# A change to a kernel

A Trainium2 kernel in raw Bass. Each change is traced through the code before it is run; then its result is given, and at the end why.

## The inputs

From the reference program:

~~~python
D_MODEL = 1024
BATCH = 1
SEQ = 1024
DEPTH = 1
DEC_BATCH = 1
DEC_SEQ = 512
PAST_LEN = 128
RWKV_HEAD = 64
RWKV_WIDTH = D_MODEL // 2
RWKV_HEADS = RWKV_WIDTH // RWKV_HEAD
DECAY_LORA = 64
ICLR_LORA = 64
GATE_LORA = 128
GN_EPS = 64e-5
MLA_HEADS = 8
QK_NOPE = 64
QK_ROPE = 32
V_HEAD = 64
Q_LORA = 768
KV_LORA = 256
ROPE_THETA = 10000.0
Q_BLOCK = 128
N_GROUPS = 4
EXPERTS_PER_GROUP = 8
N_EXPERTS = N_GROUPS * EXPERTS_PER_GROUP
TOP_K = 2
D_EXPERT = 256
MOE_BLOCK = 128
N_BRANCHES = 2
EPS = 1e-6
RWKV_COLS = 3 * RWKV_WIDTH + 2 * DECAY_LORA + 2 * ICLR_LORA + GATE_LORA
MLA_COLS = Q_LORA + KV_LORA + QK_ROPE
GATE_COLS = N_BRANCHES * D_MODEL
IN_COLS = RWKV_COLS + MLA_COLS + GATE_COLS
RWKV_SPLITS = (RWKV_WIDTH, 2 * RWKV_WIDTH, 3 * RWKV_WIDTH,
               3 * RWKV_WIDTH + DECAY_LORA, 3 * RWKV_WIDTH + 2 * DECAY_LORA,
               3 * RWKV_WIDTH + 2 * DECAY_LORA + ICLR_LORA,
               3 * RWKV_WIDTH + 2 * DECAY_LORA + 2 * ICLR_LORA)
~~~

The reference program's inputs, by name, type and shape:

~~~text
x_prompt: float32 [1, 1024, 1024]
x_sample: float32 [1, 512, 1024]
c_prompt: float32 [1, 1024]
c_sample: float32 [1, 1024]
w_ada: float32 [1, 1024, 6144]
b_ada: float32 [1, 6144]
norm1: float32 [1, 1024]
w_in: float32 [1, 1024, 5024]
shift_mu: float32 [1, 2, 1920]
decay_w0: float32 [1, 2, 512]
decay_up: float32 [1, 2, 64, 512]
iclr_a0: float32 [1, 2, 512]
iclr_up: float32 [1, 2, 64, 512]
gate_up: float32 [1, 128, 512]
k_k: float32 [1, 512]
k_a: float32 [1, 512]
r_k: float32 [1, 8, 64]
gn_w: float32 [1, 512]
gn_b: float32 [1, 512]
w_o_rwkv: float32 [1, 512, 1024]
q_a_norm: float32 [1, 768]
w_uq: float32 [1, 768, 768]
kv_a_norm: float32 [1, 256]
w_uk: float32 [1, 256, 512]
w_uv: float32 [1, 256, 512]
q_nope_norm: float32 [1, 64]
q_rope_norm: float32 [1, 32]
k_nope_norm: float32 [1, 64]
k_rope_norm: float32 [1, 32]
w_o_mla: float32 [1, 512, 1024]
b_merge: float32 [1, 2048]
w_out: float32 [1, 1024, 1024]
norm2: float32 [1, 1024]
w_rg: float32 [1, 1024, 4]
b_rg: float32 [1, 4]
w_re: float32 [1, 1024, 32]
b_re: float32 [1, 32]
w13: float32 [1, 32, 1024, 512]
w2: float32 [1, 32, 256, 1024]
~~~

## The kernel

This version passes the check below. Parts that the changes do not touch are left out, as marked.

~~~python
from contextlib import ExitStack
import numpy as np
import concourse.bass as bass
from concourse import mybir
ALU = mybir.AluOpType
ACT = mybir.ActivationFunctionType
AX = mybir.AxisListType
F32 = mybir.dt.float32
I32 = mybir.dt.int32
U32 = mybir.dt.uint32
F32R = mybir.dt.float32r
P = 128
# ... lines 13 to 15 left out
TOK = sum(SEQS)
TT = TOK // P
NB = 512
NT = TOK // NB
# ... lines 20 to 45 left out
class Scope:
# ... lines 47 to 53 left out
    def sb(self, name, shape, dt=F32):
        return self.ctx.enter_context(self.nc.sbuf_tensor(name, shape, dt))
    def ps(self, name, shape, dt=F32):
        return self.ctx.enter_context(self.nc.psum_tensor(name, shape, dt))
# ... lines 58 to 60 left out
def col(consts, name, k=0, n=None):
# ... lines 62 to 67 left out
def keep_busy(nc, consts, out, n):
    for _ in range(n):
        nc.tensor.matmul(out, consts["ident"][:], consts["p_end"][:].rearrange("p d f n -> p (d f n)"), start=True, stop=True)
# ... lines 71 to 81 left out
def modulation_and_norm(nc, dram, consts, h_hi, h_lo):
# ... lines 83 to 85 left out
    with ExitStack() as ctx:
# ... lines 87 to 138 left out
        def _(pool):
# ... lines 140 to 147 left out
            nc.gpsimd.tensor_tensor(first["low"][0][:], first["raw"][:, 0], first["high"][0][:].bitcast(F32), ALU.subtract).then_inc(first["split"][0], 1)
# ... lines 149 to 195 left out
        def _(act):
# ... lines 197 to 214 left out
            def high(t):
                act.wait_ge(m["h_act"], t + 1)
                act.wait_ge(m["h_dve"], t + 1)
                nc.scalar.copy(h_hi[:, :, toks(t)], h[:, t % 2]).then_inc(m["h_hi"], 1)
            def keep_parts(t):
# ... lines 220 to 222 left out
                nc.scalar.copy(parts[:, t % 2], ps_mod[:, t % 2]).then_inc(m["parts_kept"], 1)
# ... lines 224 to 240 left out
        def _(dve):
# ... lines 242 to 267 left out
            def low(t):
                dve.wait_ge(m["h_hi"], t + 1)
                V.tensor_tensor(h_lo[:, :, toks(t)], h[:, t % 2], h_hi[:, :, toks(t)].bitcast(F32), ALU.subtract).then_inc(m["h_lo"], 1)
# ... lines 271 to 300 left out
CH = 64
RF = 4
# ... lines 303 to 305 left out
def project_in_and_operands(nc, dram, consts, h_hi, h_lo):
    L, R = SEQS
    W = TOK + 1
    starts = (1, 513, L + 2)
    with ExitStack() as ctx:
# ... lines 311 to 337 left out
        ps = s.ps("ps_in", [P, 2, NT, NB])
# ... lines 339 to 402 left out
        def _(pool):
            def split(i, b):
# ... lines 405 to 409 left out
                nc.gpsimd.tensor_tensor(w_lo[b][:], w[:, b], w_hi[b][:].bitcast(F32), ALU.subtract).then_inc(w_split[b], 1)
# ... lines 411 to 415 left out
            def k_parts(t):
# ... lines 417 to 421 left out
                nc.gpsimd.tensor_tensor(k1[:], k, kka[:], ALU.subtract).then_inc(m["kd_parts"], 1)
# ... lines 423 to 443 left out
        def _(pe):
# ... lines 445 to 463 left out
            def spread_inverse(t):
                pe.wait_ge(m["inv_ready"], t + 1)
# ... lines 466 to 498 left out
        def _(act):
            def copy(i, b, n):
                c = 2 * i + b
                act.wait_ge(full[b][n], i + 1)
                if n == 0 and c >= 2:
                    act.wait_ge(mixed, c - 1)
                if shifted(c):
                    nc.scalar.copy(row[:, b, starts[n]:starts[n] + NB], ps[:, b, n]).then_inc(copied[b], 1)
                else:
                    g = c - N_SHIFTED
                    nc.scalar.activation(row[:, b, NB * n:NB * n + NB], ps[:, b, n], ACT.Tanh, bias=consts["half_merge"][:, g:g + 1], scale=0.5).then_inc(copied[b], 1)
            def store(c):
                act.wait_ge(mixed, c + 1)
                if shifted(c):
                    act.dma_start(dram["p_t"][c, :, 0:L], mix[:, 0:L]).then_inc(mix_stored, 16)
                    act.dma_start(dram["p_t"][c, :, L:TOK], mix[:, L + 1:W]).then_inc(mix_stored, 16)
# ... lines 515 to 558 left out
            for i in range(PAIRS):
# ... lines 560 to 568 left out
                copy(i, 0, 2)
                if t >= 0:
                    exponentials(t, 0)
                copy(i, 1, 0)
# ... lines 573 to 575 left out
                copy(i, 1, 1)
# ... lines 577 to 581 left out
                copy(i, 1, 2)
# ... lines 583 to 585 left out
        def _(dve):
            step = Chain(dve, own)
            prev, nxt = COLS["mu_prev"][0], COLS["mu_next"][0]
            def mix_rows(i, b):
# ... lines 590 to 593 left out
                if shifted(c):
                    step(nc.vector.tensor_scalar(mix[:], row[:, b, 1:1 + W], mu_c[:, c:c + 1], None, ALU.mult))
                    step(nc.vector.scalar_tensor_tensor(out=mix[:], in0=row[:, b, 0:W], scalar=consts["cols"][:, c + prev:c + prev + 1],
                                                        in1=mix[:], op0=ALU.mult, op1=ALU.add))
                    nc.vector.scalar_tensor_tensor(out=mix[:], in0=row[:, b, 2:2 + W], scalar=consts["cols"][:, c + nxt:c + nxt + 1],
# ... lines 599 to 601 left out
            def inverse_norm(t):
                dve.wait_ge(m["sqrt_ready"], t + 1)
                step(nc.vector.tensor_scalar(inv8[0:2 * RF], inv8[0:2 * RF], 1e-12, None, ALU.max))
                nc.vector.reciprocal(inv8[0:2 * RF], inv8[0:2 * RF]).then_inc(m["inv_ready"], 1)
# ... lines 606 to 611 left out
            def exponents(t, d):
# ... lines 613 to 617 left out
                if d == 0:
# ... lines 619 to 621 left out
                    step(nc.vector.tensor_tensor(chunked(e_in[d][:]), chunked(cum[:]), total, ALU.subtract))
                    nc.vector.tensor_tensor(e_ex[d][:], e_in[d][:], th_w[d][:], ALU.subtract).then_inc(m["e_ready"], 1)
                else:
                    step(nc.vector.tensor_tensor_scan(flat(e_ex[d]), reset[:], flat(th_w[d]), 0.0, ALU.mult, ALU.add))
                    nc.vector.tensor_tensor(e_in[d][:], th_w[d][:], e_ex[d][:], ALU.subtract).then_inc(m["e_ready"], 1)
# ... lines 627 to 662 left out
HEADS = 8
BLK = 32
LEVELS = 5
def wkv_scan(nc, dram, consts):
    with ExitStack() as ctx:
        s = Scope(nc, ctx)
        H = HEADS
        N = TT
        RUNS = ((0, SEQS[0] // P), (SEQS[0] // P, TT))
        AR, BK, LB = 3, 3, 3
        mask = s.sb("tri_mask", [P, 2, 3, CH])
        lmask = s.sb("level_mask", [P, LEVELS, CH])
        ident32 = s.sb("ident_blocks", [P, BLK])
        blk = s.sb("block_selectors", [P, 4])
        ar = s.sb("wkv_alpha_rho", [P, AR, 2, RF, 4 * CH])
        bk = s.sb("wkv_beta_kappa", [P, BK, 2, RF, 4 * CH])
        v = s.sb("wkv_v", [P, 2, RF, P])
        uv = s.sb("wkv_uv", [P, 2, 2, 2, H, CH])
        bk_tok = s.sb("wkv_bk_tok", [P, 2, 4, RF, P])
        lbm = s.sb("wkv_lbm", [P, LB, 4, H, P])
        nt = s.sb("wkv_nt", [P, 2, 2 * H, CH])
# ... lines 684 to 690 stand in the diff
        pp = s.sb("wkv_p", [P, H, CH])
        s0 = s.sb("wkv_state_decayed", [P, 2, RF, CH])
        s1 = s.sb("wkv_state_decayed_twice", [P, 2, RF, CH])
# ... lines 694 to 704 stand in the diff
        ar_loaded = [s.sem(f"wkv_ar_loaded{b}") for b in range(AR)]
        bk_loaded = [s.sem(f"wkv_bk_loaded{b}") for b in range(BK)]
        v_loaded = s.sem("wkv_v_loaded")
        y_stored = [s.sem(f"wkv_y_stored{b}") for b in range(2)]
        block = ctx.enter_context(nc.Block())
        def where(i, d):
            first, end = RUNS[int(i >= RUNS[1][0])]
            return i if d == 0 else first + end - 1 - i
        def chunk(k, d):
            return k if d == 0 else 1 - k
        def half(g):
            return slice(64 * g, 64 * g + 64)
        def quad(c, b):
# ... lines 718 to 723 stand in the diff
            n, to = where(i + k, d), 1 - chunk(k, d)
            return consts["p_end"][:, d, f, 2 * n + to:2 * n + to + 1]
        heads = [(g, f) for f in range(RF) for g in range(2)]
        RUN_ENDS = (RUNS[0][1], RUNS[1][1])
        @block.sync
        def _(sp):
# ... lines 730 to 732 left out
            sp.dma_start(blk[:], dram["block_selectors"][:, :]).then_inc(m["consts_in"], 16)
            def load_ar(i):
                if i >= AR:
                    sp.wait_ge(m["start_full"], 2 * (i - AR) + 2)
                for d in range(2):
                    sp.dma_start(ar[:, i % AR, d], dram["wkv_in"][d, where(i, d), :, 0]).then_inc(ar_loaded[i % AR], 16)
            def load_bk(i):
                if i >= BK:
                    sp.wait_ge(m["bk_turned"], 2 * (i - BK) + 2)
                for d in range(2):
                    sp.dma_start(bk[:, i % BK, d], dram["wkv_in"][d, where(i, d), :, 1]).then_inc(bk_loaded[i % BK], 16)
# ... lines 744 to 750 left out
            def store(i, k):
                sp.wait_ge(m["y_kept"], 2 * i + k + 1)
                for d in range(2):
                    c = chunk(k, d)
                    sp.dma_start(dram["wkv_y"][d, where(i, d), half(c)], y[half(1 - c), k]).then_inc(y_stored[k], 16)
# ... lines 756 to 776 left out
        def _(pe):
            ident = consts["ident"][:]
            def products(i, d, c):
                n = 2 * d + c
                if n == 0:
                    pe.wait_ge(ar_loaded[i % AR], 32 * (i // AR) + 32)
                    pe.wait_ge(bk_loaded[i % BK], 32 * (i // BK) + 32)
                    if i >= 1:
                        pe.wait_ge(m["v_kept"], i)
                else:
# ... lines 787 to 793 stand in the diff
                pe.wait_ge(v_loaded, 64 * i + 64)
                if i >= 1:
                    pe.wait_ge(m["mv_kept"], 2 * i)
                else:
                    pe.wait_ge(m["lbm_ready"], 4)
                for d in range(2):
                    for f in range(RF):
                        mm = nc.tensor.transpose(G[:, d, P * f:P * f + P], v[:, d, f], ident)
                mm.then_inc(m["v_turned"], 1)
            def turn_bk(i, d):
# ... lines 804 to 809 left out
                for c in range(2):
                    for f in range(RF):
                        mm = nc.tensor.transpose(G[:, c, P * f:P * f + P], bk[:, i % BK, d, f, pair(c)], ident)
                mm.then_inc(m["bk_turned"], 1)
            def mask_v(i, k):
                if k == 0:
                    pe.wait_ge(m["bk_kept"], 2 * i + 2)
                    pe.wait_ge(m["v_kept"], i + 1)
                else:
                    pe.wait_ge(m["mv_kept"], 2 * i + 1)
                for g, f in heads:
# ... lines 821 to 843 stand in the diff
                for h in range(H):
# ... lines 845 to 860 stand in the diff
                pe.wait_ge(m["y_kept"], 2 * i + k)
                for n, (f, d) in enumerate((f, d) for f in range(RF) for d in range(2)):
                    c = chunk(k, d)
                    for g in range(2):
                        mm = nc.tensor.matmul(Q[:, g, d, CH * f:CH * f + CH], ar[half(g), i % AR, d, f, pair(c)], s0[half(g), c, f],
                                              start=(n == 0), stop=True, skip_group_check=True)
                mm.then_inc(m["start_full"], 1)
            def from_values(i, k):
                pe.wait_ge(m["inv_ready"], i + 1)
                pe.wait_ge(m["p_ready"], 2 * i + k + 1)
# ... lines 871 to 877 stand in the diff
                for f in range(RF):
                    for d in range(2):
                        c = chunk(k, d)
                        for g in range(2):
                            mm = nc.tensor.matmul(S[half(g), c, CH * f:CH * f + CH], bk_tok[:, i % 2, 2 * d + c, f, half(g)], uv[:, i % 2, c, d, 2 * f + g],
                                                  start=True, stop=True)
                mm.then_inc(m["s_full"], 1)
            def update_output(i, k):
# ... lines 886 to 892 stand in the diff
                if j < 0:
# ... lines 894 to 904 stand in the diff
                    idle(j, 24)
                    level_z(j + 1, 1)
                    dense(j)
                    idle(j, 3)
                if seq:
                    from_state(j, 0)
                    fill(j, 3)
                if inner:
                    level_xz(j + 1, 1)
                    dense(j)
                    idle(j, 3)
# ... lines 916 to 918 left out
                if inner:
                    turn_v(j + 1)
                    level_z(j + 1, 2)
                    idle(j, 3)
# ... lines 923 to 929 left out
                if inner:
                    level_xz(j + 1, 2)
                    dense(j)
                    idle(j, 3)
# ... lines 934 to 940 left out
                if inner:
                    level_z(j + 1, 3)
                    dense(j)
                    idle(j, 3)
# ... lines 945 to 949 left out
                if inner:
                    level_xz(j + 1, 3)
                    idle(j, 3)
                if seq:
                    update_state(j, 1)
                if inner:
# ... lines 956 to 958 left out
                    idle(j, 3)
                if seq:
                    update_output(j, 1)
                if inner:
# ... lines 963 to 965 left out
                    idle(j, 3)
# ... lines 967 to 969 left out
                    idle(j, 3)
                    mask_v(j + 1, 1)
                    cross_product(j + 1)
            fill(N - 1, 10)
        @block.scalar
        def _(act):
# ... lines 976 to 983 stand in the diff
                    act.wait_ge(m["y_full"], 2 * (i - 2) + 2)
                for c in range(2):
                    ins = nc.scalar.copy(uv[half(1 - c), i % 2, c].rearrange("p d h t -> p d (h t)"), G[half(1 - c)])
                ins.then_inc(m["v_kept"], 1)
            def keep_bk(i, d):
                act.wait_ge(m["bk_turned"], 2 * i + d + 1)
                if i >= 2:
                    act.wait_ge(m["s_full"], 2 * (i - 2) + 2)
                nc.scalar.copy(bk_tok[:, i % 2, 2 * d:2 * d + 2].rearrange("p c f t -> p c (f t)"), G[:]).then_inc(m["bk_kept"], 1)
            def keep_u(i, k):
                act.wait_ge(m["u_full"], 2 * i + k + 1)
                for d in range(2):
                    c = chunk(k, d)
                    ins = nc.scalar.mul(uv[half(c), i % 2, c, d], W[half(c)], -1.0)
                ins.then_inc(m["u_kept"], 1)
            def decay_again(i, k):
# ... lines 1000 to 1002 left out
                for d in range(2):
                    c = chunk(k, d)
                    for f in range(RF):
                        ins = nc.scalar.mul(s1[:, 1 - c, f], s0[:, c, f], decay(i, k, d, f))
                ins.then_inc(m["s1_ready"], 1)
            def keep_nt(i):
                act.wait_ge(m["lbm_ready"], 4 * i + 4)
                if i >= 2:
                    act.wait_ge(m["half_full"], i - 1)
                    act.wait_ge(m["lev_ready"], LEVELS * (i - 1))
                for c in range(2):
                    ins = nc.scalar.copy(nt[half(c), i % 2].rearrange("p (d h) t -> p d h t", d=2),
                                         lbm[half(c), i % LB].rearrange("p (d c) h t -> p d c h t", d=2)[:, :, c, :, CH * c:CH * c + CH])
                ins.then_inc(m["nt_ready"], 1)
            def keep_mv(i, k):
                act.wait_ge(m["mv_full"], 2 * i + k + 1)
                if i >= 1:
                    act.wait_ge(m["y_kept"], 2 * (i - 1) + k + 1)
# ... lines 1021 to 1046 stand in the diff
                    keep_mv(j + 1, 0)
                    keep_half(j + 1)
                    keep_mv(j + 1, 1)
        @block.gpsimd
        def _(pool):
            pool.wait_ge(m["consts_in"], 64)
            def level(i, l):
                if l == 0:
                    pool.wait_ge(m["nt_ready"], i + 1)
                    if i >= 1:
                        pool.wait_ge(m["xt_first"], i)
                elif i >= 1:
                    pool.wait_ge(m["z_full"], 4 * (i - 1) + l)
                nc.gpsimd.tensor_tensor(lev[:, l], nt[:, i % 2], lmask[:, l].unsqueeze(1).to_broadcast([P, 2 * H, CH]), ALU.mult).then_inc(m["lev_ready"], 1)
            def first_inverse(i):
                pool.wait_ge(m["lev_ready"], LEVELS * i + 1)
# ... lines 1063 to 1065 left out
                nc.gpsimd.tensor_tensor(xt[:, i % 2], ident32[:].unsqueeze(1).to_broadcast([P, 2 * H, BLK]), lev[:, 0, :, 0:BLK], ALU.subtract).then_inc(m["x1_part"], 1)
                pool.wait_ge(m["x1_part"], i + 1)
                nc.gpsimd.tensor_tensor(xt[:, i % 2], xt[:, i % 2], lev[:, 0, :, BLK:CH], ALU.subtract).then_inc(m["xt_first"], 1)
            def spread_blocks(i):
                pool.wait_ge(m["x_ready"], LEVELS * i + LEVELS)
                pool.wait_ge(m["u_full"], 2 * i)
                nc.gpsimd.tensor_scalar(inv[:, :, 0:BLK], xt[:, i % 2], blk[:, 0:1], None, ALU.mult)
                nc.gpsimd.tensor_scalar(inv[:, :, BLK:CH], xt[:, i % 2], blk[:, 1:2], None, ALU.mult).then_inc(m["inv_parts"], 1)
# ... lines 1074 to 1084 left out
        def _(dve):
            dve.wait_ge(m["consts_in"], 64)
            def mask_products(i, d, c):
                n = 2 * d + c
                dve.wait_ge(m["products"], 4 * i + n + 1)
                if i >= LB:
                    dve.wait_ge(m["y_full"], 2 * (i - LB) + 2)
                nc.vector.tensor_tensor(lbm[:, i % LB, n].rearrange("p h (a t) -> p h a t", a=2), G[:].rearrange("p b (f a t) -> p (b f) a t", f=RF, a=2),
                                        mask[:, d, c:c + 2].unsqueeze(1).to_broadcast([P, H, 2, CH]), ALU.mult).then_inc(m["lbm_ready"], 1)
            def turned(dst, src):
                flat = lambda a: a.rearrange("p h t -> p (h t)")
                return nc.vector.transpose(flat(dst), flat(src))
            def first_turn(i):
                dve.wait_ge(m["xt_first"], i + 1)
                if i >= 2:
                    dve.wait_ge(m["half_full"], i - 1)
# ... lines 1101 to 1107 stand in the diff
            def whole_inverse(i):
                dve.wait_ge(m["cross_full"], i + 1)
# ... lines 1110 to 1116 stand in the diff
                dve.wait_ge(m["mv_kept"], 2 * i + k + 1)
                dve.wait_ge(m["u_full"], 2 * i + k)
                for d in range(2):
                    c = chunk(k, d)
                    ins = nc.vector.tensor_tensor(pp[half(c)].rearrange("p (g f) t -> p g (f t)", g=2), Q[half(c), :, d],
                                                  mv[half(c), k, 1 - c].rearrange("p (g x) -> p g x", g=2), ALU.add)
                ins.then_inc(m["p_ready"], 1)
            def add_y(i, k):
# ... lines 1125 to 1127 left out
                for d in range(2):
                    c = 1 - chunk(k, d)
                    ins = nc.vector.tensor_tensor(y[half(c), k].rearrange("p (f g t) -> p g f t", f=RF, g=2), Q[half(c), :, d].rearrange("p g (f t) -> p g f t", f=RF),
                                                  mv[half(c), k, c].rearrange("p (g f t) -> p g f t", g=2, f=RF), ALU.add)
# ... lines 1132 to 1183 left out
NOPE, ROPE = 64, 32
# ... lines 1185 to 1192 left out
def mla_project(nc, dram, consts):
    with ExitStack() as ctx:
# ... lines 1195 to 1226 left out
        ps_q = s.ps("ps_q", [P, 2, 512])
        ps_kv = s.ps("ps_kv", [P, 2, 512])
        ps_st = s.ps("ps_stats", [P, 512])
        ps_kpe = s.ps("ps_k_pe_turned", [P, ROPE])
        ps_t = s.ps("ps_heads_turned", [HD, 2, 512])
# ... lines 1232 to 1364 left out
        def _(act):
# ... lines 1366 to 1370 left out
            def high_latents(t):
                if t >= 2:
                    act.wait_ge(m["kv_full"], t - 1)
                nc.scalar.copy(lat_hi[:, t % 2], latent(t)).then_inc(m["lat_high"], 1)
# ... lines 1375 to 1377 left out
            def keep_q(t):
# ... lines 1379 to 1385 left out
                nc.scalar.mul(two(raw[:, t % 2, 0:QW]), ps_q[:, :, 0:HQ], rstd_l[:, t % 2, 0:1]).then_inc(m["q_kept"], 1)
            def keep_kpe(t):
                act.wait_ge(m["kpe_turned"], t + 1)
                nc.scalar.activation(sq_kpe[:], ps_kpe[:], ACT.Square, accum_out=ss[:, t % 2, 3 * HEADS:3 * HEADS + 1])
                nc.scalar.copy(raw_kpe[:, t % 2], ps_kpe[:]).then_inc(m["kpe_kept"], 1)
            def keep_kv(t):
                act.wait_ge(m["kv_full"], t + 1)
                nc.scalar.activation(sq[:, QW:QW + 512], ps_kv[:, 0], ACT.Square, scale=rstd_l[:, t % 2, 1:2])
                nc.scalar.mul(raw[:, t % 2, QW:QW + 512], ps_kv[:, 0], rstd_l[:, t % 2, 1:2]).then_inc(m["k_kept"], 1)
                act.wait_ge(v_stored[t % 2], 16 * (t // 2))
                nc.scalar.mul(v_out[:, t % 2], ps_kv[:, 1], rstd_l[:, t % 2, 1:2]).then_inc(m["v_kept"], 1)
# ... lines 1397 to 1399 left out
            def keep_turned(t):
                for g in (0, 2):
# ... lines 1402 to 1404 left out
                    nc.scalar.mul(outq[:, t % 2, 4 * g:4 * g + 4].rearrange("d u t -> d (u t)"), ps_t[:, 0], gain[0:HD, g // 2:g // 2 + 1]).then_inc(m["out_act"], 1)
            high_latents(0)
            square_latents(0)
            for k in range(QF):
                act.wait_ge(wq_loaded[k], 16)
                nc.scalar.mul(wq[0][:, k], wq_raw[:, k], col(consts, "qa_norm", k, 1)).then_inc(m["wq_high"], 1)
            latent_root(0)
            for k in range(KVF):
                act.wait_ge(wk_loaded[k], 32)
                nc.scalar.mul(wk[0][:, k], wk_raw[:, k], col(consts, "kva_norm", k, 1)).then_inc(m["wk_high"], 1)
# ... lines 1415 to 1438 left out
        def _(pool):
            def rope_heads(t):
# ... lines 1441 to 1445 left out
                half = ROPE // 2
                for i, (first, n, sem) in enumerate(((0, HEADS, m["turning_q"]), (HEADS, 1, m["turning_k"]))):
# ... lines 1448 to 1451 left out
                    nc.gpsimd.tensor_tensor(b[:, :, half:ROPE], x[:, :, 0:half], sin[:, :, half:ROPE], ALU.mult).then_inc(sem, 1)
# ... lines 1453 to 1462 left out
        def _(dve):
            def low_latents(t):
# ... lines 1465 to 1467 left out
                nc.vector.tensor_tensor(lat_lo[:, t % 2], latent(t), lat_hi[:, t % 2].bitcast(F32), ALU.subtract).then_inc(m["lat_low"], 1)
# ... lines 1469 to 1533 left out
            for k in range(QF):
                dve.wait_ge(m["wq_high"], k + 1)
                nc.vector.scalar_tensor_tensor(out=wq[1][:, k], in0=wq_raw[:, k], scalar=col(consts, "qa_norm", k, 1), in1=wq[0][:, k].bitcast(F32),
                                               op0=ALU.mult, op1=ALU.subtract).then_inc(m["wq_low"], 1)
            latent_var(0)
            for k in range(KVF):
                dve.wait_ge(m["wk_high"], k + 1)
                nc.vector.scalar_tensor_tensor(out=wk[1][:, k], in0=wk_raw[:, k], scalar=col(consts, "kva_norm", k, 1), in1=wk[0][:, k].bitcast(F32),
                                               op0=ALU.mult, op1=ALU.subtract).then_inc(m["wk_low"], 1)
# ... lines 1543 to 1571 left out
def attention(nc, dram, consts, om_t):
    with ExitStack() as ctx:
        s = Scope(nc, ctx)
        QT, RAW = 2, ATT_RAW
# ... lines 1576 to 1583 left out
        inv = s.sb("att_inverse", [P, 2, QT])
# ... lines 1585 to 1600 left out
        N, G = len(units), len(groups)
# ... lines 1602 to 1611 left out
        K, Q = 0, 1
        parts = [(0, h, kind, at) for h in range(2) for kind, at in ((K, half_0), (Q, half_0), (K, half_1))]
        split_at, needed = {}, {}
        for pair in range(PAIRS):
# ... lines 1616 to 1629 left out
        def _(sp):
            def load(i):
                pair, h, kind, at = parts[i]
                if i >= RAW:
                    sp.wait_ge(m["low"], i - RAW + 1)
                sp.dma_start(raw[:, i % RAW], dram["qk_t"][2 * pair + h + (HEADS if kind == K else 0), :, at]).then_inc(raw_in[i % RAW], 16)
            def load_v(pair):
                sp.dma_start(v[:, :, P * pair:P * pair + P], dram["v_mla"][:, :, P * pair:P * pair + P].rearrange("t p v -> p t v")).then_inc(v_loaded[pair], 16)
# ... lines 1638 to 1645 left out
        def _(pe):
            def scores(n):
                g, js, h = units[n]
                pair, t0, t, nk = groups[g]
# ... lines 1650 to 1674 left out
            def values(g, i):
                pair, t0, t, nk = groups[g]
                if g % len(rows) == 0 and i == 0:
                    pe.wait_ge(v_loaded[pair], 16)
# ... lines 1679 to 1701 left out
        def _(act):
            def split_high(i):
                pair, h, kind, at = parts[i]
                act.wait_ge(raw_in[i % RAW], 16 * (i // RAW) + 16)
                if pair > 0:
                    used = U0 // 2 if kind == Q and at == half_0 else UP if at == last else U0
                    act.wait_ge(m["s_full"], UP * (pair - 1) + used)
                nc.scalar.copy((k_hi, q_hi)[kind][:, h, at], raw[:, i % RAW]).then_inc(m["high"], 1)
            def exponentials(n):
                g, js, h = units[n]
                act.wait_ge(m["max_ready"], n + 1)
                if n >= 2:
                    act.wait_ge(m["t_full"], n - 1)
                    act.wait_ge(m["inv_ready"], n - 1)
# ... lines 1716 to 1723 left out
            def keep_turned(n):
# ... lines 1725 to 1729 left out
                nc.scalar.copy(prob_t[:, g % 2, h, 0:4, P * j:P * j + P], ps_t[:, 0].rearrange("p (c x) -> p c x", x=P)).then_inc(m["t_copied_act"], 1)
            def keep_spread(g):
# ... lines 1732 to 1734 left out
                nc.scalar.copy(spread[:, g % 2], ps_o[:, g % 2, 1]).then_inc(m["spread_kept"], 1)
# ... lines 1736 to 1748 left out
        def _(dve):
            def split_low(i):
                pair, h, kind, at = parts[i]
                dve.wait_ge(m["high"], i + 1)
                nc.vector.tensor_tensor((k_lo, q_lo)[kind][:, h, at], raw[:, i % RAW], (k_hi, q_hi)[kind][:, h, at].bitcast(F32),
                                        ALU.subtract).then_inc(m["low"], 1)
# ... lines 1755 to 1771 left out
            def inverse(n):
                js = units[n][1]
                dve.wait_ge(m["p_ready"], n + 1)
                nc.vector.reciprocal(inv[:, n % 2, 0:len(js)], total[:, n % 2, 0:len(js)]).then_inc(m["inv_ready"], 1)
            def widen(n):
                g, js, h = units[n]
                dve.wait_ge(m["inv_ready"], n + 1)
# ... lines 1779 to 1783 left out
            def keep_output(g):
                pair, t0, t, nk = groups[g]
                dve.wait_ge(m["spread_kept"], g + 1)
                nc.vector.tensor_tensor(om_t[:, pair, P * t:P * t + P * QT], ps_o[:, g % 2, 0], spread[:, g % 2], ALU.mult).then_inc(m["o_ready"], 1)
# ... lines 1788 to 1802 left out
EXPERTS, GROUPS, PER_GROUP = 32, 4, 8
ROUTER = GROUPS + EXPERTS
def finish_and_merge(nc, dram, consts, om_t, merged):
    with ExitStack() as ctx:
# ... lines 1807 to 1824 left out
        ps = s.ps("ps_branch", [P, 2, NB])
# ... lines 1826 to 1834 left out
        half = NT * DF
# ... lines 1836 to 1845 left out
        def _(sp):
# ... lines 1847 to 1851 left out
            def load_gate(u):
                a, df, n = units[u]
                if u >= GB:
# ... lines 1855 to 1857 left out
                    else:
                        sp.wait_ge(m["added"], v - half + 1)
# ... lines 1860 to 1961 left out
        def _(act):
            def om_high(n):
                nc.scalar.copy(src_hi[:, :, cols(n)], om_t[:, :, cols(n)]).then_inc(m["om_hi"], 1)
            def oa_high(n):
                act.wait_ge(m["oa"], (n + 1) * NB // PB)
                act.wait_ge(m["full"], half - NT + n + 1)
                nc.scalar.copy(src_hi[:, :, cols(n)], om_t[:, :, cols(n)]).then_inc(m["oa_hi"], 1)
            def w_high(w):
# ... lines 1970 to 1972 left out
                nc.scalar.copy(w_hi[:, w % 2], w_raw[:, w % RB]).then_inc(m["w_hi"], 1)
# ... lines 1974 to 1996 left out
        def _(dve):
            def om_low(n):
                dve.wait_ge(m["om_hi"], n + 1)
                nc.vector.tensor_tensor(src_lo[:, :, cols(n)], om_t[:, :, cols(n)], src_hi[:, :, cols(n)].bitcast(F32), ALU.subtract).then_inc(m["om_lo"], 1)
            def oa_low(n):
                dve.wait_ge(m["oa_hi"], n + 1)
                nc.vector.tensor_tensor(src_lo[:, :, cols(n)], om_t[:, :, cols(n)], src_hi[:, :, cols(n)].bitcast(F32), ALU.subtract).then_inc(m["oa_lo"], 1)
            def w_low(w):
                dve.wait_ge(m["w_hi"], w + 1)
                nc.vector.tensor_tensor(w_lo[:, w % 2], w_raw[:, w % RB], w_hi[:, w % 2].bitcast(F32), ALU.subtract).then_inc(m["w_lo"], 1)
            def gate_unit(u):
# ... lines 2008 to 2010 left out
                if a == 1:
                    nc.vector.tensor_tensor(merged[:, df, cols(n)], ps[:, u % 2], gate[:, u % GB], ALU.mult).then_inc(m["gated"], 1)
                else:
                    nc.vector.tensor_tensor(gate[:, u % GB], ps[:, u % 2], gate[:, u % GB], ALU.mult).then_inc(m["gated"], 1)
# ... lines 2015 to 2092 left out
    at, out = 0, {}
# ... lines 2094 to 2104 left out
def output_and_router(nc, dram, consts, merged, logits):
    G, E, T = GROUPS, EXPERTS, TT
    own = consts["routes"]
    with ExitStack() as ctx:
# ... lines 2109 to 2121 left out
        before, not_before = s.sb("before_high", [P, P], F32R), s.sb("not_before_high", [P, P], F32R)
# ... lines 2123 to 2130 left out
        ps = [s.ps(f"ps_out{b}", [P, 2, 512]) for b in range(2)]
# ... lines 2132 to 2197 left out
        def _(pe):
# ... lines 2199 to 2202 left out
            def half(t, n):
                for k in range(DF):
                    mm = part(t, n, k)
                return mm
# ... lines 2207 to 2242 left out
            for t in range(2, TT):
# ... lines 2244 to 2253 left out
                half(t, 1).then_inc(m["full"], 1)
# ... lines 2255 to 2267 left out
        def _(act):
            def stage_high(t):
                if t >= 2:
                    act.wait_ge(m["full"], t - 1)
                nc.scalar.copy(stage_hi[:, t % 2], tile(t)).then_inc(m["hi_ready"], 1)
            def copy_turned(t):
# ... lines 2274 to 2278 left out
                nc.scalar.copy(h2_t[:].rearrange("p (a k) t -> p a (k t)", a=2), ps_t[:]).then_inc(m["t_copied"], 1)
            stage_high(0)
            stage_high(1)
            for k in range(DF):
                act.wait_ge(w_loaded[k % 4], 16 * (k // 4) + 16)
                nc.scalar.copy(w_hi[:, k], w_now[:, k % 4]).then_inc(m["w_hi_ready"], 1)
# ... lines 2285 to 2300 left out
        def _(dve):
            def stage_low(t):
                dve.wait_ge(m["hi_ready"], t + 1)
                nc.vector.tensor_tensor(stage_lo[:, t % 2], tile(t), stage_hi[:, t % 2].bitcast(F32), ALU.subtract).then_inc(m["staged"], 1)
# ... lines 2305 to 2346 left out
            for k in range(DF):
                dve.wait_ge(m["w_hi_ready"], k + 1)
                nc.vector.tensor_tensor(w_lo[:, k], w_now[:, k % 4], w_hi[:, k].bitcast(F32), ALU.subtract).then_inc(m["w_split"], 1)
# ... lines 2350 to 2355 left out
            do(V.tensor_copy(before[:], table("before")))
            do(V.tensor_scalar(not_before[:], table("before"), -1.0, 1.0, ALU.mult, ALU.add))
# ... lines 2358 to 2398 left out
D_EXPERT = 256
# ... lines 2400 to 2411 left out
def route_and_experts(nc, dram, consts, merged, logits, weight):
    with ExitStack() as ctx:
        s = Scope(nc, ctx)
        G, E, T, F2, HK = GROUPS, EXPERTS, TT, D_EXPERT // P, DF // 2
        KT = TOP * T
# ... lines 2417 to 2453 left out
        shift, full, row, blk = (view(n, KT) for n in ("shift", "full", "row", "blk"))
# ... lines 2455 to 2457 left out
        xt = s.sb("xb_turned", [P, DF, P])
# ... lines 2459 to 2463 left out
        pair = lambda n: [s.sem(f"moe_{n}{b}") for b in range(2)]
# ... lines 2465 to 2471 left out
        def slot(t, b):
            if not isinstance(t, int):
                t = STATIC - 2 + b
            return (t - 1) % SLOTS if t > 0 else SLOTS
# ... lines 2476 to 2491 left out
        def _(sp):
            def load_w13(t, b, h, e, first=False):
# ... lines 2494 to 2502 left out
                sp.dma_start(at[:, ks(h)], src).then_inc(w13_in[slot(t, b)][h], 16)
# ... lines 2504 to 2594 left out
        def _(pe):
            def keep_busy(n):
                for _ in range(n):
                    nc.tensor.matmul(ps_xy[0][:, 0, 0:NTABLES], consts["ident"][:], consts["tables"][:], start=True, stop=True)
# ... lines 2599 to 2617 left out
            def into_hidden(t, b):
# ... lines 2619 to 2625 left out
                for h in range(2):
                    if plain:
                        pe.wait_ge(w13_in[slot(t, b)][h], slot_turn(t, b))
# ... lines 2629 to 2675 left out
        def _(act):
            nc.scalar.activation(g_exp, g_exp, ACT.Exp).then_inc(m["g_exp"], 1)
            nc.scalar.activation(ratio, ratio, ACT.Exp).then_inc(m["ratio"], 1)
            def rows_high(t, b):
# ... lines 2680 to 2686 left out
                nc.scalar.copy(out, ps_xy[b][:]).then_inc(m["x_hi"], 1)
            def weights_high(t, b, h):
                act.wait_ge(w13_in[slot(t, b)][h], slot_turn(t, b))
# ... lines 2690 to 2694 left out
                nc.scalar.copy(w_hi[:, ks(h)], w13_at[slot(t, b)][:, ks(h)]).then_inc(m["w_hi"], 1)
# ... lines 2696 to 2862 left out
def encoder(nc, dram):
    with ExitStack() as ctx:
        s = Scope(nc, ctx)
        consts = {
            "cols": s.sb("cols", [P, NCOLS]),
            "ident": s.sb("ident", [P, P]),
            "ones": s.sb("ones", [P, P]),
            "mod": s.sb("mod", [P, 6, 2, DF]),
            "scale1": s.sb("scale1", [P, 2, DF]),
# ... lines 2872 to 2876 left out
        with ExitStack() as inner:
            hs = Scope(nc, inner)
# ... lines 2879 to 2918 left out
def _tiles(w, width):
    K, M = w.shape
# ... lines 2921 to 2951 left out
def more_layouts(out, one):
# ... lines 2953 to 2974 left out
    inv = np.float32(1.0) / (np.float32(10000.0) ** (np.arange(0, ROPE, 2, dtype=np.float32) / np.float32(ROPE)))
# ... lines 2976 to 3009 left out
~~~

## The check

Each version is built for the chip and then run in the instruction-level simulator with its race detector on. The run must end, and the outputs must be finite and agree with the reference within bounds. A version can fail by a data race, a semaphore race, a deadlock, NaN or inf, wrong values, a read of memory that it has not written, or a refusal by the build. The simulator fills memory that was never written with NaN and refuses most reads of bytes that still belong to an earlier tile. The race detector takes semaphore waits and drains, with what follows from them, as order. Queue order serves between TensorE's matmuls and transposes, except in the row-tile case below; on another engine it does not order a compute instruction's write after an earlier compute instruction's read, whatever the distance. It also counts as data races, when nothing orders them, two engines on one PSUM bank and 32-partition quadrant, reads included; two matmuls from different row tiles of one tiling mode into one bank and quadrant; and two Pool instructions in which different Q7 cores both read or both write the same 16 partitions, the cores being counted from each operand's start partition. A wait on an engine's compute instruction covers its earlier compute instructions. Most reads of SBUF or PSUM bytes last written under another tensor's name are refused, padding included.

## Change 1, to the kernel above

~~~diff
--- before.py
+++ after.py
@@ -684,7 +684,8 @@
         lev = s.sb("wkv_levels", [P, LEVELS, 2 * H, CH])
         x = s.sb("wkv_x", [P, 2, 2 * H, BLK])
         xt = s.sb("wkv_xt", [P, 2, 2 * H, BLK])
-        z = s.sb("wkv_z", [P, 2 * H, CH])
+        z = s.sb("wkv_z", [P, 2, H, CH])
+        xt_over = s.sb("wkv_xt_over", [P, H, BLK])
         half_inv = s.sb("wkv_half_inverse", [P, 2 * H, BLK])
         inv = s.sb("wkv_inverse", [P, 2 * H, CH])
         mv = s.sb("wkv_mv", [P, 2, 2, H * CH])
@@ -694,11 +695,12 @@
         y = s.sb("wkv_y_tile", [P, 2, H * CH])
         Q = s.ps("ps_wkv_q", [P, 2, 2, RF * CH])
         W = s.ps("ps_wkv_w", [P, H, CH])
+        crossed = W[:].rearrange("p h t -> p (h t)").rearrange("p (d h t) -> p d h t", d=2, t=BLK)
         S = s.ps("ps_wkv_s", [P, 2, RF * CH])
-        LV = s.ps("ps_wkv_levels", [P, 2, 2 * H, BLK])
+        LV = s.ps("ps_wkv_levels", [P, 2, 2, H, BLK])
         G = s.ps("ps_wkv_g", [P, 2, 512])
         names = ("consts_in", "v_turned", "v_kept", "bk_turned", "bk_kept", "products", "lbm_ready", "nt_ready",
-                 "mv_full", "mv_kept", "lev_ready", "x_ready", "xt_ready", "x1_part", "xt_first",
+                 "mv_full", "mv_kept", "lev_ready", "x_ready", "xt_ready", "xt_over", "x1_part", "xt_first",
                  "z_full", "z_kept", "xz_full", "half_full", "half_kept", "cross_full", "inv_parts", "inv_ready",
                  "start_full", "p_ready", "u_full", "u_kept", "s_full", "y_full", "y_kept", "s1_ready", "s0_ready")
         m = {n: s.sem("wkv_" + n) for n in names}
@@ -718,6 +720,11 @@
             return slice(64 * c + 32 * b, 64 * c + 32 * b + 32)
         def hh(g, f):
             return g * RF + f
+        def slot(c, g, f):
+            return (g ^ c) * RF + f
+        def by_side(a):
+            return a.rearrange("p (d b f) t -> p d b (f t)", d=2, b=2)
+        level_tiles = [(d, f, c, b) for d in range(2) for f in range(RF) for c, b in ((0, 0), (1, 1), (0, 1), (1, 0))]
         def pair(c):
             return slice(2 * CH * c, 2 * CH * c + 2 * CH)
         def decay(i, k, d, f):
@@ -787,7 +794,7 @@
                     pe.wait_ge(m["lbm_ready"], 4 * i + n)
                 for f in range(RF):
                     for g in range(2):
-                        mm = nc.tensor.matmul(G[:, g, P * f:P * f + P], bk[half(g), i % BK, d, f, pair(c)], ar[half(g), i % AR, d, f, pair(c)],
+                        mm = nc.tensor.matmul(G[:, g ^ c, P * f:P * f + P], bk[half(g), i % BK, d, f, pair(c)], ar[half(g), i % AR, d, f, pair(c)],
                                               start=True, stop=True)
                 mm.then_inc(m["products"], 1)
             def turn_v(i):
@@ -821,23 +828,24 @@
                     for d in range(2):
                         c = chunk(k, d)
                         r = 1 - c
-                        mm = nc.tensor.matmul(G[:, r, CH * hh(g, f):CH * hh(g, f) + CH], lbm[half(r), i % LB, 2 * d + c, hh(g, f)],
+                        mm = nc.tensor.matmul(G[:, r, CH * hh(g, f):CH * hh(g, f) + CH], lbm[half(r), i % LB, 2 * d + c, slot(c, g, f)],
                                               uv[half(r), i % 2, c, d, 2 * f + g], start=True, stop=True)
                 mm.then_inc(m["mv_full"], 1)
             def level_z(i, l):
                 pe.wait_ge(m["lev_ready"], LEVELS * i + l + 1)
                 pe.wait_ge(m["x_ready"], LEVELS * i + l)
-                for h in range(2 * H):
-                    for c in range(2):
-                        mm = nc.tensor.matmul(LV[half(c), 0, h], lev[half(c), l, h], x[half(c), i % 2, h], start=True, stop=True)
+                for d, f, c, b in level_tiles:
+                    h = H * d + RF * b + f
+                    mm = nc.tensor.matmul(LV[half(b), c, 0, RF * d + f], lev[half(c), l, h], x[half(c), i % 2, h], start=True, stop=True)
                 mm.then_inc(m["z_full"], 1)
             def level_xz(i, l):
                 pe.wait_ge(m["z_kept"], 4 * i + l)
                 if l == 1 and i >= 1:
                     pe.wait_ge(m["inv_ready"], i)
-                for h in range(2 * H):
-                    for c in range(2):
-                        mm = nc.tensor.matmul(LV[half(c), 1, h], z[half(c), h], xt[half(c), i % 2, h], start=True, stop=True)
+                pe.wait_ge(m["xt_over"], 4 * i + l)
+                for d, f, c, b in level_tiles:
+                    right = xt[half(c), i % 2, H * d + RF * b + f] if b == c else xt_over[half(b), RF * d + f]
+                    mm = nc.tensor.matmul(LV[half(c), b, 1, RF * d + f], z[half(b), c, RF * d + f], right, start=True, stop=True)
                 mm.then_inc(m["xz_full"], 1)
             def half_product(i):
                 pe.wait_ge(m["x_ready"], LEVELS * i + LEVELS)
@@ -845,16 +853,18 @@
                     for d in range(2):
                         for c in range(2):
                             a, b = quad(c, d), quad(c, 1 - d)
-                            mm = nc.tensor.matmul(LV[b, 0, H * d + h], nt[a, i % 2, H * d + h, BLK * (1 - d):BLK * (1 - d) + BLK], x[a, i % 2, H * d + h],
+                            mm = nc.tensor.matmul(LV[b, d, 1, h], nt[a, i % 2, H * d + h, BLK * (1 - d):BLK * (1 - d) + BLK], x[a, i % 2, H * d + h],
                                                   start=True, stop=True)
                 mm.then_inc(m["half_full"], 1)
             def cross_product(i):
                 pe.wait_ge(m["half_kept"], i + 1)
+                if i >= 1:
+                    pe.wait_ge(m["u_kept"], 2 * i)
                 for h in range(H):
                     for d in range(2):
                         for c in range(2):
                             a, b = quad(c, d), quad(c, 1 - d)
-                            mm = nc.tensor.matmul(LV[a, 1, H * d + h], half_inv[b, H * d + h], xt[b, i % 2, H * d + h], start=True, stop=True)
+                            mm = nc.tensor.matmul(crossed[a, d, h], half_inv[b, H * d + h], xt[b, i % 2, H * d + h], start=True, stop=True)
                 mm.then_inc(m["cross_full"], 1)
             def from_state(i, k):
                 pe.wait_ge(m["s0_ready"], 2 * i + k + 1)
@@ -871,7 +881,7 @@
                 for g, f in heads:
                     for d in range(2):
                         c = chunk(k, d)
-                        mm = nc.tensor.matmul(W[half(c), 2 * f + g], inv[half(c), H * d + hh(g, f)], pp[half(c), hh(g, f)], start=True, stop=True)
+                        mm = nc.tensor.matmul(W[half(c), 2 * f + g], inv[half(c), H * d + slot(c, g, f)], pp[half(c), hh(g, f)], start=True, stop=True)
                 mm.then_inc(m["u_full"], 1)
             def update_state(i, k):
                 pe.wait_ge(m["u_kept"], 2 * i + k + 1)
@@ -886,7 +896,7 @@
                 for g, f in heads:
                     for d in range(2):
                         c = chunk(k, d)
-                        mm = nc.tensor.matmul(Q[half(1 - c), g, d, CH * f:CH * f + CH], lbm[half(c), i % LB, 2 * d + c, hh(g, f), CH - CH * c:2 * CH - CH * c],
+                        mm = nc.tensor.matmul(Q[half(1 - c), g, d, CH * f:CH * f + CH], lbm[half(c), i % LB, 2 * d + c, slot(c, g, f), CH - CH * c:2 * CH - CH * c],
                                               uv[half(c), i % 2, c, d, 2 * f + g], start=False, stop=True, skip_group_check=True)
                 mm.then_inc(m["y_full"], 1)
             def idle(j, n):
@@ -894,11 +904,13 @@
                     keep_busy(nc, consts, W[:].rearrange("p h t -> p (h t)")[:, 0:2 * RF * TOK // CH], n)
             def dense(j):
                 if j == N - 2:
+                    pe.wait_ge(m["inv_ready"], j + 1)
                     keep_busy(nc, consts, W[:].rearrange("p h t -> p (h t)")[:, 0:2 * RF * TOK // CH], 2)
             def fill(j, n):
                 if j == N - 1:
-                    keep_busy(nc, consts, LV[:, 0].rearrange("p h t -> p (h t)")[:, 0:2 * RF * TOK // CH], n)
-            idle(-2, 20)
+                    keep_busy(nc, consts, LV[:, 0, 0].rearrange("p h t -> p (h t)")[:, 0:2 * RF * TOK // CH], n)
+            for at in (0, H * CH // 3, H * CH - 2 * RF * TOK // CH):
+                keep_busy(nc, consts, W[:].rearrange("p h t -> p (h t)")[:, at:at + 2 * RF * TOK // CH], 7)
             for j in range(-2, N):
                 seq, inner, ahead = j >= 0, 0 <= j + 1 < N, j + 2 < N
                 if inner:
@@ -976,8 +988,18 @@
             act.wait_ge(m["consts_in"], 64)
             def keep_z(i, l):
                 act.wait_ge(m["z_full"], 4 * i + l)
-                nc.scalar.mul(z[:, :, 0:BLK], LV[:, 0], blk[:, 0:1])
-                nc.scalar.mul(z[:, :, BLK:CH], LV[:, 0], blk[:, 1:2]).then_inc(m["z_kept"], 1)
+                nc.scalar.mul(z[:, :, :, 0:BLK], LV[:, :, 0], blk[:, 0:1])
+                nc.scalar.mul(z[:, :, :, BLK:CH], LV[:, :, 0], blk[:, 1:2]).then_inc(m["z_kept"], 1)
+            def copy_over(i, l):
+                if l == 1:
+                    act.wait_ge(m["xt_first"], i + 1)
+                else:
+                    act.wait_ge(m["xt_ready"], 4 * i + l - 1)
+                if i >= 1 or l >= 2:
+                    act.wait_ge(m["xz_full"], 4 * i + l - 1)
+                for b in range(2):
+                    ins = nc.scalar.copy(xt_over[half(b)].rearrange("p (d f) t -> p d (f t)", d=2), by_side(xt[half(1 - b), i % 2])[:, :, b])
+                ins.then_inc(m["xt_over"], 1)
             def keep_v(i):
                 act.wait_ge(m["v_turned"], i + 1)
                 if i >= 2:
@@ -1021,26 +1043,30 @@
                 nc.scalar.copy(mv[:, k], G[:]).then_inc(m["mv_kept"], 1)
             def keep_half(i):
                 act.wait_ge(m["half_full"], i + 1)
-                nc.scalar.copy(half_inv[:], LV[:, 0]).then_inc(m["half_kept"], 1)
+                nc.scalar.copy(half_inv[:].rearrange("p (d h) t -> p d h t", d=2), LV[:, :, 1]).then_inc(m["half_kept"], 1)
             for j in range(-2, N):
                 seq, inner, ahead = j >= 0, 0 <= j + 1 < N, j + 2 < N
                 if inner:
+                    copy_over(j + 1, 1)
                     keep_z(j + 1, 1)
                 if seq:
                     decay_again(j, 0)
                     keep_u(j, 0)
                 if inner:
+                    copy_over(j + 1, 2)
                     keep_v(j + 1)
                     keep_z(j + 1, 2)
                 if seq:
                     decay_again(j, 1)
                 if inner:
+                    copy_over(j + 1, 3)
                     keep_z(j + 1, 3)
                 if seq:
                     keep_u(j, 1)
                 if ahead:
                     keep_nt(j + 2)
                 if inner:
+                    copy_over(j + 1, 4)
                     keep_bk(j + 1, 0)
                     keep_z(j + 1, 4)
                     keep_bk(j + 1, 1)
@@ -1101,7 +1127,7 @@
                 turned(x[:, i % 2], xt[:, i % 2]).then_inc(m["x_ready"], 1)
             def next_inverse(i, l):
                 dve.wait_ge(m["xz_full"], 4 * i + l)
-                nc.vector.tensor_tensor(xt[:, i % 2], xt[:, i % 2], LV[:, 1], ALU.subtract).then_inc(m["xt_ready"], 1)
+                nc.vector.tensor_tensor(by_side(xt[:, i % 2]), by_side(xt[:, i % 2]), LV[:, :, 1].rearrange("p b (d f) t -> p d b (f t)", d=2), ALU.subtract).then_inc(m["xt_ready"], 1)
             def next_turn(i, l):
                 dve.wait_ge(m["xt_ready"], 4 * i + l)
                 turned(x[:, i % 2], xt[:, i % 2]).then_inc(m["x_ready"], 1)
@@ -1110,7 +1136,7 @@
                 dve.wait_ge(m["inv_parts"], i + 1)
                 for d, (at, sign) in enumerate(((slice(BLK, CH), blk[:, 2:3]), (slice(0, BLK), blk[:, 3:4]))):
                     hs = slice(H * d, H * d + H)
-                    ins = nc.vector.scalar_tensor_tensor(out=inv[:, hs, at], in0=LV[:, 1, hs], scalar=sign, in1=inv[:, hs, at], op0=ALU.mult, op1=ALU.add)
+                    ins = nc.vector.scalar_tensor_tensor(out=inv[:, hs, at], in0=crossed[:, d], scalar=sign, in1=inv[:, hs, at], op0=ALU.mult, op1=ALU.add)
                 ins.then_inc(m["inv_ready"], 1)
             def add_p(i, k):
                 dve.wait_ge(m["start_full"], 2 * i + k + 1)
~~~

### Trace

1. Hunks in order.
- `z` becomes [P,2,H,CH]; new SBUF `xt_over` [P,H,BLK].
- `crossed` is a view of W; LV becomes [P,2,2,H,BLK].
- New semaphore `xt_over`.
- Helpers `slot`, `by_side`, `level_tiles`.
- `products` writes `G[:, g ^ c]`.
- `mask_v`, `from_values`, `update_output` use `slot`.
- `level_z` gets new outputs; `level_xz` gets new outputs and operands, and a wait on `xt_over`.
- `half_product` writes `LV[b, d, 1, h]`.
- `cross_product` writes `crossed` and waits on `u_kept`.
- `dense` waits on `inv_ready`; `fill` targets `LV[:,0,0]`; three warm-ups into W replace `idle(-2, 20)`.
- `keep_z`, new `copy_over`, `keep_half`, ScalarE order.
- `next_inverse` and `whole_inverse` reads.

2. Space. LV holds 2·2·8·32·4 = 4096 B, as before. Index 1 selects the bank (2048 B), and index 2 the half bank. Earlier, `LV[:,0]` (z side) and `LV[:,1]` (xz side) lay in separate banks; now both sides share each bank. PSUM banks: Q 2, W 1, S 1, LV 2, G 2 = 8. `xt_over` adds 1 KiB.

3. Bounds. TOK = 1536, N = 12, and 2·4·1536/64 = 192. `LV[:,0,0]` has 256 columns, so 192 fits. The warm-ups start at 0, 170 and 320, covering 0–192, 170–362, 320–512: all of W. `whole_inverse` reads `crossed[:, d]` on all partitions, while `cross_product` writes only `quad(c, d)`; the warm-ups have written the remainder under W's name. `keep_half` reads `LV[:,:,1]` whole, which `level_xz` wrote over all c and b beforehand.

4. Head slots. After `products`, the lbm head index is (g^c)·RF+f = `slot(c,g,f)` for n = 2d+c. `keep_nt` copies lbm index c to `half(c)`, so nt, lev, x, xt and inv carry slot order per half. `mask_v` reads `lbm[..., 2d+c, slot(c,g,f)]`, the same c as the product. `from_values` reads `inv[half(c), H*d+slot]` against `pp[.., hh]`, which is true head order. The indices agree.

5. Level values. `level_z` puts tile (c, slot side b) at partitions `half(b)`, bank c. `keep_z` copies to `z[half(b), c, RF*d+f]`. `level_xz` needs xt of (half c, side b) on `half(b)`. For b ≠ c, c = 1−b, and `copy_over` writes `by_side(xt[half(1-b)])[:, :, b]` into `xt_over[half(b)]`, which matches. The output at `LV[half(c), b, 1, RF*d+f]` is read as "p d b (f t)", matching `by_side`. The blk masks depend on the quadrant within a half by use; their contents are left out. The ScalarE copy moves 64 partitions between starts 0 and 64; on its legality the Trainium skill does not say.

6. Row tiles. In `level_z` the row tile is `half(c)` and the bank is c: one row tile per bank. In `level_xz` row `half(b)` writes bank b. Both close by index. In `half_product`, row `quad(c,d)` writes quadrant `quad(c,1-d)` of bank d, one row tile per cell. In `cross_product` all go to the W bank, quadrant `quad(c,d)` from row `quad(c,1-d)`, which is one to one.

7. Does `level_z(i,l)` collide with VectorE's `next_inverse(i,l-1)` on LV? It waits `x_ready ≥ 5i+l`. For i=0, l=2 the value 2 comes from `next_turn(0,1)`, which waits `xt_ready ≥ 1`, the `next_inverse` read. For l=1, `x_ready ≥ 5i+1` is `first_turn(i)`, a VectorE instruction whose wait covers earlier ones such as `next_inverse(i-1,4)`, given value 5i precedes it. That wait closes the question.

8. Does `level_xz` collide with `keep_z`? `z_kept ≥ 4i+l` orders it. `next_inverse(i,l)` waits `xz_full`, which follows `z_kept`, so the ScalarE and VectorE reads are apart. `keep_z(i,l+1)` waits `z_full`, which follows step 7's chain. `keep_z`'s write of `z` after `level_xz(i,l)`'s read is covered by the later `z_full` on TensorE.

9. `half_product(i)` writes the bytes `next_inverse(i,4)` reads; `x_ready ≥ 5i+5` covers that. Does `level_z(i+1,1)` collide with `keep_half(i)`? `cross_product(i)` precedes it in TensorE's program and waits `half_kept ≥ i+1`. The same wait covers `level_xz(i+1,1)` and `fill`.

10. `copy_over` reading xt. For l=1 it waits `xt_first ≥ i+1`; for (0,2) `xt_ready ≥ 1`; for (11,4) `≥ 47`, which is `next_inverse(11,3)`. The next write of xt, `next_inverse(i,l)`, waits `xz_full`, behind `xt_over ≥ 4i+l`. Overwriting `xt_over` waits `xz_full ≥ 4i+l-1`: (1,1) needs 4, which is `level_xz(0,4)`. Increments run one per call, 1..48, equal to 4i+l.

11. Deadlock in the ScalarE order? `copy_over(j+1,2)` needs `level_xz(j+1,1)`, which TensorE issues after `from_state(j,0)` and before `turn_v`. The preceding `keep_u(j,0)` needs `from_values(j,0)`, which is placed in left-out lines; its old order already held. `copy_over(j+1,3)` needs `level_xz(j+1,2)`, whose `z_kept` is earlier on ScalarE. `copy_over(j+1,4)` comes before `keep_bk(j+1,0)` and needs `level_xz(j+1,3)`, printed before lines 956–958; `turn_bk` placement is left out. No printed cycle appears.

12. W's new users. `cross_product(j+1)` waits `u_kept ≥ 2j+2`, which is `keep_u(j,1)`, issued earlier on ScalarE. `whole_inverse(i)` reads after `cross_full`. `from_values(i,k)` rewrites W after `inv_ready ≥ i+1`. `keep_u` follows `u_full`, so ScalarE and VectorE reads are apart.

13. `idle(j)` for j<0 writes W. In trip −1 the last idle precedes `cross_product(0)`, and `whole_inverse(0)` follows it. In trip 0 idle is silent. Full-array writes then 32-row writes are different tiling modes on one queue.

14. `dense(j)` at j = N−2 = 10 writes `W[:, 0:192]` on all partitions. The last `cross_product` before it is `cross_product(10)`, at the end of trip 9. `whole_inverse(10)` raises `inv_ready` to 11, and the new wait is `j+1` = 11, which is exact. No cycle arises, since `whole_inverse(10)` needs only trip-9 work and `spread_blocks(10)` with `u_full ≥ 20`. Later `dense(10)` calls stand against `keep_u(10,k)` reads. The one after `level_xz(11,1)` precedes `from_values(10,0)` by position, if that sits in lines 916–918. The one after `level_xz(11,2)` follows `z_kept` from `keep_z(11,2)`, which ScalarE issues after `keep_u(10,0)`. The one after `level_z(11,3)` depends on where `from_values(10,1)` stands; those lines are left out, and the change did not move them.

15. `fill(11)` writes LV bank 0 in the last trip. The readers `keep_half(11)` and `next_inverse(11,4)` are behind `half_kept ≥ 12` and `x_ready ≥ 60`. `whole_inverse` no longer reads LV.

16. Accumulation bits. W and LV matmuls all use `start=True, stop=True`, so clearing a shared bank's bits leaves the data intact and harms no group. Q's groups are untouched.

17. Weighing. No printed line yields a race, cycle or index mismatch. The riskiest new access is `dense`/`from_values` writing W while VectorE reads `crossed`, closed by `pe.wait_ge(m["inv_ready"], j + 1)` and `inv_ready ≥ i+1`. Next is the merged LV banks, closed by the `x_ready` and `half_kept` waits. Residual doubt lies with the partition-shifting copy and the unseen order lines. The forecast is a pass.

Verdict before the run: it passes the check (chance of passing: 77 in 100).

### Result

The version passed the check. It also gave the right result on a Trainium2 chip.

## Why change 1 passed

A near version read memory that it had not written, or went out of bounds:

~~~text
RuntimeError: Attempt to read data for psum tensor ps_wkv_w (id: 10) accessed memory that's potentially conflicting with
  - ps_in (line 57, 
~~~

From that version to this one:

~~~diff
--- before.py
+++ after.py
@@ -910,5 +910,6 @@
                 if j == N - 1:
                     keep_busy(nc, consts, LV[:, 0, 0].rearrange("p h t -> p (h t)")[:, 0:2 * RF * TOK // CH], n)
-            idle(-2, 20)
+            for at in (0, H * CH // 3, H * CH - 2 * RF * TOK // CH):
+                keep_busy(nc, consts, W[:].rearrange("p h t -> p (h t)")[:, at:at + 2 * RF * TOK // CH], 7)
             for j in range(-2, N):
                 seq, inner, ahead = j >= 0, 0 <= j + 1 < N, j + 2 < N
~~~

The weakest place is the new read of `crossed[:, d]` in `whole_inverse`. It takes all 128 partitions, 256 columns for each d. `cross_product` writes `crossed[a, d, h]` with `a = quad(c, d)`: partitions 0–31 and 64–95 for d = 0, and 32–63 and 96–127 for d = 1. The other two quadrants of each column half get no write from it.

The check's rule decides the case: most reads of SBUF or PSUM bytes last written under another tensor's name are refused, and this one is. The warm-up loop closes it. Its offsets 0, 170 and 320, each 192 columns wide, cover columns 0–511 on all partitions under W's name, ahead of `cross_product(0)` on TensorE's queue, and `whole_inverse` waits on `cross_full`.

The near version has `idle(-2, 20)`, which writes only `[:, 0:192]`. Columns 192–255 of partitions 32–63 and 96–127, and columns 256–511 of partitions 0–31 and 64–95, stay unwritten under `ps_wkv_w`, and the message lists `ps_in` as the conflicting tensor. It names no instruction; the reader is likely `whole_inverse(0)`, issued before any `from_values` fills W. Before the change that read took `LV[:, 1, hs]`, which `level_xz` had written whole. The skipped quadrants are multiplied by `sign`, whose values are left out; no chip run of the near version is shown.

The trace in hindsight. Step 3 decided it: it recounted the warm-ups as 0–192, 170–362 and 320–512 and tied them to the quadrants that `cross_product` skips. Step 17 ranked W's ordering as the riskiest access and left out the coverage from step 3, the point on which the near version failed.

Steps 5, 7, 11 and 14 rested on left-out lines: the `blk` contents, the order of VectorE calls, and the places of `from_values` and `turn_bk`. The simulator pass shows that those orders hold under the race detector and that the build accepts the `copy_over` copy between partition starts 0 and 64. The chip run shows that copy gives right values.

To carry over. When a change moves a PSUM read to another tensor or view, list by partition quadrant and column what is written under that tensor's name before the first read. Filler matmuls may be the only writers of the part that the real producer skips, so add up their column ranges.
